# A change to a kernel

A Trainium2 kernel in raw Bass for eight cores. Each change is traced through the code before it is run; then its result is given, and at the end why.

## The inputs

From the reference program:

~~~python
D_MODEL = 1024
BATCH = 1
SEQ = 1024
DEPTH = 1
CHUNK = 64
MEM_LEN = 256
Q_BLOCK = 128
FOX_HEADS = 8
FOX_HEAD_DIM = 64
FOX_WIDTH = FOX_HEADS * FOX_HEAD_DIM
FORGET_BIAS = 2.0
SSM_GROUP = 16
SSM_WIDTH = 512
SSM_GROUPS = SSM_WIDTH // SSM_GROUP
SSM_STATE = 64
DT_MIN = 1e-3
DT_MAX = 1e-1
CA_HEADS = 8
CA_HEAD_DIM = 64
CA_WIDTH = CA_HEADS * CA_HEAD_DIM
CA_LEFT_CHUNKS = 8
CA_BAND = (CA_LEFT_CHUNKS + 1) * CHUNK
REL_MIN = -(CHUNK - 1)
REL_MAX = 4 * CHUNK
N_REL = REL_MAX - REL_MIN + 1
N_BRANCH = 3
XA_HEADS = 4
XA_HEAD_DIM = D_MODEL // XA_HEADS
D_FF = 2816
CONV_WIDTH = 3
DN_ALPHA = (2 * DEPTH) ** 0.25
DN_BETA = (8 * DEPTH) ** -0.25
LN_EPS = 1e-5
NEG_INF = -1e30
_SPLITS = (FOX_WIDTH, FOX_WIDTH, FOX_WIDTH, FOX_HEADS, SSM_WIDTH,
           CA_WIDTH, CA_WIDTH, CA_WIDTH, D_MODEL, D_MODEL, D_MODEL)
N_IN = sum(_SPLITS)
kernel_name = "hybrid_fox_s5_chunkattn_deepnorm"
~~~

The reference program's inputs, by name, type and shape, before any split over the cores:

~~~text
x: float32 [1, 1024, 1024]
mem: float32 [1, 256, 1024]
w_in: float32 [1, 1024, 6664]
b_in: float32 [1, 6664]
ssm_lambda_re: float32 [1, 32, 64]
ssm_lambda_im: float32 [1, 32, 64]
ssm_log_dt: float32 [1, 32]
ssm_b_re: float32 [1, 32, 64, 16]
ssm_b_im: float32 [1, 32, 64, 16]
ssm_c_re: float32 [1, 32, 16, 64]
ssm_c_im: float32 [1, 32, 16, 64]
ssm_d: float32 [1, 512]
ca_rel_bias: float32 [1, 8, 320]
w_fox_o: float32 [1, 512, 1024]
w_ssm_glu: float32 [1, 512, 2048]
w_ca_o: float32 [1, 512, 1024]
w_o: float32 [1, 1024, 1024]
xa_wq: float32 [1, 1024, 1024]
xa_wkv: float32 [1, 1024, 2048]
xa_wo: float32 [1, 1024, 1024]
ffn_w_up: float32 [1, 1024, 5632]
ffn_conv_w: float32 [1, 3, 2816]
ffn_conv_b: float32 [1, 2816]
ffn_w_down: float32 [1, 2816, 1024]
ln_g: float32 [1, 3, 1024]
ln_b: float32 [1, 3, 1024]
~~~

## The kernel

This version passes the check below. Parts that the changes do not touch are left out, as marked.

~~~python
from contextlib import ExitStack
import concourse.bass as bass
from concourse import mybir
F32 = mybir.dt.float32
F32R = mybir.dt.float32r
BF16 = mybir.dt.bfloat16
ALU = mybir.AluOpType
ACT = mybir.ActivationFunctionType
AXX = mybir.AxisListType.X
CORES = 8
P = 128
D = 1024
S = 1024
KD = D // P
HALF = 512
HD = 64
HEADS = 8
PAIRS = HEADS // 2
QN = S // CORES
HALO = 2
OWN = QN + HALO
NX = S + HALO
PRIOR = NX - OWN
NPB = PRIOR // P
K0 = HALO
CA0 = NX - OWN - 8 * 64 - 64 + HALO
CAK = NX - CA0
CAQ = 640
CAH = 576
MEM = 256
XH_HEADS = 4
FF_TILES = 22
ALPHA = 2.0 ** 0.25
LN_EPS = 1e-5
DOUBLED = 2.0
EPS = (DOUBLED * DOUBLED * LN_EPS, LN_EPS)
NEG = -1e30
LOWEST = -3.0e38
TWO_PI = 6.283185307179586
RND = 12582912.0
PI_A = 6.28125
PI_B = 1014.0 / 2 ** 19
PI_C = TWO_PI - PI_A - PI_B
ST = 16
NPRM = 17
VN = 132
PC = 4 * 256
STAGES = (("su", 2), ("fk", 2), ("fv", 2), ("ck", 2), ("cv", 2), ("fq", 2), ("cq", 2), ("gs", 4),
# ... lines 49 to 55 left out
NA = SLOT0["fq"]
RAW_A = 2
RING = 4
PAIR_LIST = []
# ... lines 60 to 70 left out
PAIR_PIECE = {m: pcs for m, (_, _, pcs) in enumerate(PAIR_LIST)}
STAGE_PAIRS = {n: [m for m, (s, _, _) in enumerate(PAIR_LIST) if s == n] for n, _ in STAGES[5:]}
SLOT_END = {q // 2: m for m, pcs in PAIR_PIECE.items() for q in pcs}
LO_POOL = [2, 3]
def ring_place(q):
    return q % RING
def lo_count(q):
    return sum((k in LO_POOL) == (q in LO_POOL) for k in range(q + 1))
EXTRA_HOMES = ((8, PAIR0["km"] - 1), (9, PAIR0["km"] - 1), (10, PAIR0["km"] - 1), (11, PAIR0["km"] - 1),
               (12, PAIR0["vl"]), (13, PAIR0["xo"]))
def homes():
    place, gate = {n: n % RAW_A for n in range(NA)}, {}
    free = [(-1, b) for b in range(8)] + sorted((m, b) for b, m in EXTRA_HOMES)
    for n in range(NA, N_SLOTS):
        gate[n], place[n] = free.pop(0)
        free = sorted(free + [(SLOT_END[n], place[n])])
    return place, gate
HOME, HOME_GATE = homes()
def pair_bank(m):
    name, j, _ = PAIR_LIST[m]
    if name == "vl":
        return 2
    if name in ("up", "down"):
        return 4 + (m - PAIR0["up"]) % 4
    return 4 + m % 2
PAIR_BANK = [pair_bank(m) for m in range(len(PAIR_LIST))]
PAIR_BEFORE = [max((k for k in range(m) if PAIR_BANK[k] == PAIR_BANK[m]), default=None)
               for m in range(len(PAIR_LIST))]
ACT_EMPTIES = ("fq", "cq", "gs", "gate", "km", "vm", "vl", "xq")
def emptied_count(m):
    act = PAIR_LIST[m][0] in ACT_EMPTIES
    return sum((PAIR_LIST[k][0] in ACT_EMPTIES) == act for k in range(m + 1))
T_BANK = (2, 6)
X_BANK, XT_BANK, XV_BANK = (0, 1, 4, 5, 6), (7, 6), (0, 1)
CK_CHUNK = CAK // 2
BLOCKS = []
# ... lines 107 to 113 left out
    BLOCKS += [(SLOT0["ck"] + _s, "ck", 2 * _s + f, c) for f in range(2) for c in range(2)]
for _s in range(2):
    BLOCKS += [(SLOT0["cv"] + _s, "cv", _s, b) for b in range(6)]
FIRST = {}
for _j, (_s, _, _, _) in enumerate(BLOCKS):
    FIRST.setdefault(_s, _j)
N_BLOCKS = len(BLOCKS)
EARLY_BLOCKS = 2
SCAN_LAG = 3
TABLE_GROUPS = ST // 2
TURN_AFTER = {FIRST[SLOT0["fk"] + 1] + _h: range(4 * _h, 4 * _h + 4) for _h in range(2)}
G_AFTER = {}
for _t, _b in enumerate([1, 1, 2, 2, 3, 3] + [4, 4, 5, 6, 7, 8, 9, 10, 10, 11]):
    G_AFTER.setdefault(FIRST[SLOT0["fk"] + 1] + _b, []).append(_t)
assert FIRST[SLOT0["fv"]] == FIRST[SLOT0["fk"] + 1] + 4
SCAN_AFTER = {FIRST[SLOT0["fv"] + 1] + 4 + 5 * k // 4: k for k in range(ST + SCAN_LAG)}
UNITS = [("fox", -1)] + [("fox", h) for h in range(HEADS)] + [("ca", -1)] + [("ca", h) for h in range(HEADS)]
N_UNITS = len(UNITS)
FIRST_FILL = STAGE_PAIRS["gs"][0]
_fill = STAGE_PAIRS["gs"][1:] + STAGE_PAIRS["glu"] + STAGE_PAIRS["gate"] + STAGE_PAIRS["foxo"][:2]
FILL_COUNT = (N_UNITS - 1) * [1] + [4]
assert len(FILL_COUNT) == N_UNITS and sum(FILL_COUNT) == len(_fill)
FILL = [_fill[sum(FILL_COUNT[:u]):sum(FILL_COUNT[:u + 1])] for u in range(N_UNITS)]
B_COL = {"fk": 0, "ck": 4, "fv": 8, "cv": 12, "su": 16, "fq": 20, "cq": 24, "gate": 28}
N_SMALL = 15
EXP_STEP, SIN_STEP = 4, 15
def gate_tile(m):
    stage, j, _ = PAIR_LIST[m]
    return KD + 2 * j if stage == "gs" or j >= 4 else 2 * j
def unit_width(u):
    kind, h = UNITS[u]
    return S if kind == "fox" else CAH if h < 0 else CAQ
def turns(u):
    kind, h = UNITS[u]
    if kind == "fox":
        cols = [(P * b, b) for b in range(8)]
    elif h < 0:
        cols = [(0, 0)] + [(64 + P * b, b + 1) for b in range(4)]
    else:
        cols = [(P * b, b) for b in range(5)]
    return [cols[:4], cols[4:]]
def hybrid_layer(nc, xT, x_own, memT, w_slots, w_ff, b_ff, b_cols, su_bias, valid_u, valid_k, fox_halo_mask,
                 ca_mask, ca_halo_mask, halo_on, g_row, b_row, back_count, lam_re, lam_im, log_dt, b_re, b_im, c_re, c_im,
                 ssm_d, rel, rel_halo, conv, ln_cols, cum_scratch, out):
    with ExitStack() as ctx:
        sem = lambda name: ctx.enter_context(nc.semaphore(name))
        base, KB = 16512, 1024
        def at(name, kb, cols, dt=F32):
            return nc.alloc_sbuf_tensor_at(name, [P, cols], dt, offset=base + int(kb * KB))
        XH, XL = at("XH", 0, KD * NX, F32R), at("XL", 32.25, KD * NX, F32R)
        WH, WL = at("WH", 80.5, RING * PC, F32R), at("WL", 96.5, RING * PC, F32R)
        KTF, VF = at("KTF", 112.5, PAIRS * S), at("VF", 128.5, 8 * HALF)
        KTC, VC = at("KTC", 144.5, PAIRS * CAK), at("VC", 155.5, 6 * HALF)
        VT = at("VT", 167.5, ST * 2 * VN)
        XRAW = at("XRAW", 112.5, KD * NX)
        TT_ = at("TT", 120.5, ST * 2 * P)
        DBL = at("DBL", 128.5, 2 * ST * 64)
        BTMP = at("BTMP", 136.5, 256)
        TJ = at("TJ", 128.5, ST * 2 * P)
        BRAW, CRAW, BBAR = at("BRAW", 167.5, 512), at("CRAW", 169.5, 512), at("BBAR", 171.5, 512)
        FFB, FFE = at("FFB", 173.5, S), at("FFE", 177.5, S)
        UTOK = at("UTOK", 144.5, NPB * HALF)
        WFFH, WFFL = at("WFFH", 159, KD * P, F32R), at("WFFL", 163, KD * P, F32R)
        MG_ = at("MAGS", 159, ST * P)
        R12 = at("R12", 159, 2 * ST * 2 * NPB)
        ZZ = at("ZZ", 161, 2 * ST * NPB)
        SS = at("SS", 162.5, 2 * ST * NPB)
        HT_ = at("HORNER", 164, 2 * ST * NPB)
        IDN, ONES = at("IDN", 184, P), at("ONES", 184.5, P)
        IDB, CMB = at("IDB", 185, P, BF16), at("CMB", 185.25, P, BF16)
        BC, WARM = at("BC", 185.5, 52), at("WARM", 185.71875, 1)
        CONV, LNC = at("CONV", 185.75, FF_TILES * 4), at("LNC", 186.125, 4 * KD)
        DC = at("DC", 186.375, 8)
        MX = at("MX", 186.5, 8)
        UOWN = at("UOWN", 186.5625, PAIRS * OWN)
        PRM = at("PRM", 188.625, ST * NPRM)
        SP = at("SP", 189.75, 24 * ST)
        BT, CT = at("BT", 191.25, 4 * 256), at("CT", 195.25, ST * 64)
        BP = at("BP", 199.25, 2 * 512)
        GT = at("GT", 203.25, 2 * 448)
        VK8 = at("VK8", 203.25, S)
        VROW, SUB = at("VROW", 203.25, PRIOR), at("SUB", 191.25, HALF)
        BACKN = at("BACKN", 167, P)
        WFF = at("WFF", 207.25, 64)
        T4, YG = at("T4", 199.25, 4 * OWN), at("YG", 201.3125, 4 * OWN)
        P4, HH = at("P4", 203.375, 4 * OWN), at("HH", 205.4375, 4 * OWN)
        RAWS = [at(f"RAW{b}", kb, 2048) for b, kb in enumerate(
            (64.5, 72.5, 80.5, 96.5, 88.5, 104.5, 0, 8, 175.75, 189, 133.5, 141.5, 167.5, 16))]
        SB = at("SB", 16, 2 * S)
        MB = at("MB", 24, 2 * S)
        PT = at("PT", 32, 2 * 8 * OWN)
        SBH, MBH = at("SBH", 40.25, S), at("MBH", 44.25, S)
        HT = at("HT", 48.25, 2 * P)
        GATES = at("GATES", 49.5, 24 * OWN)
        TG = at("TG", 62, 2 * 2 * OWN)
        QF, QC = at("QF", 175.75, PAIRS * OWN), at("QC", 177.8125, PAIRS * OWN)
        OF, OC = at("OF", 179.875, PAIRS * OWN), at("OC", 181.9375, PAIRS * OWN)
        XRES = at("XRES", 201.25, KD * OWN)
        QBD = {"fox": at("QBDF", 205.3125, 64), "ca": at("QBDC", 205.5625, 64)}
        CAM, CAMH = at("CAM", 193, CAQ), at("CAMH", 195.5, CAH)
        MGD = at("MGD", 112.5, KD * OWN)
        RT, SQ = at("RT", 125, KD * OWN), at("SQ", 129.25, KD * OWN)
        MRAW = at("MRAW", 167.5, KD * MEM)
        KM, VM = at("KM", 157.5, KD * MEM), at("VM", 16, 2 * D)
        QX, OXP = at("QX", 24.25, KD * OWN), at("OXP", 28.5, KD * OWN)
        SX, PTX = at("SX", 57, XH_HEADS * MEM), at("PTX", 39, 2 * 2 * OWN)
        MXX = at("MXX", 56, 4 * (XH_HEADS + 1))
        SXH, HTX = at("SXH", 41.25, MEM), at("HTX", 42.25, 2 * 8)
        QBX = at("QBX", 42.5, 64)
        XF = at("XF", 44.5, KD * OWN)
        LNT = at("LNT", 49.5, 4 * OWN)
        HP = at("HP", 112.5, FF_TILES * QN)
        CV, GL = at("CV", 62, 2 * QN), at("GL", 63, 2 * QN)
        YT, XFT = at("YT", 149.5, D), at("XFT", 153.5, D)
        GROW, BROW = at("GROW", 157.5, D), at("BROW", 161.5, D)
        STATS = at("STATS", 56.25, 4 * 6 + 8)
        PS = ctx.enter_context(nc.psum_tensor("PS", [P, 8 * HALF], F32))
        bank = lambda b: PS[:, b * HALF:(b + 1) * HALF]
        v3 = lambda t, k, n: t[:, :].rearrange("p (k n) -> p k n", k=k)
        v4 = lambda t, k, c, n: t[:, :].rearrange("p (k c n) -> p k c n", k=k, c=c)
# ... lines 234 to 236 left out
        uown, qf, qc, of, oc = (v3(t, PAIRS, OWN) for t in (UOWN, QF, QC, OF, OC))
        rt, sq, xf, qx, mgd, xres = (v3(t, KD, OWN) for t in (RT, SQ, XF, QX, MGD, XRES))
        ktf, ktc, vf, vc = v3(KTF, PAIRS, S), v3(KTC, PAIRS, CAK), v3(VF, 8, HALF), v3(VC, 6, HALF)
        pt = v4(PT, 2, 8, OWN)
        vt = v4(VT, ST, 2, VN)
        utok = v3(UTOK, NPB, HALF)
        pair_out = lambda m, w=OWN: bank(PAIR_BANK[m])[:, 0:2 * w].rearrange("p (f n) -> p f n", f=2)
        def wh(q):
            return WH[:, ring_place(q) * PC:(ring_place(q) + 1) * PC]
        def wl(q):
            return WL[:, ring_place(q) * PC:(ring_place(q) + 1) * PC]
        def loads_before(n):
            return sum(HOME[k] == HOME[n] for k in range(n + 1))
        def raw_piece(q):
            return RAWS[HOME[q // 2]][:, q % 2 * PC:(q % 2 + 1) * PC]
        params, wff_loaded, sub_loaded = sem("params_loaded"), sem("ff_weights_loaded"), sem("su_bias_loaded")
        xraw = [sem(f"x_loaded{k}") for k in range(KD)]
        x_hi, x_lo, wff_hi, wff_lo = sem("x_hi"), sem("x_lo"), sem("ff_hi"), sem("ff_lo")
        raw = [sem(f"w_loaded{b}") for b in range(len(RAWS))]
        w_hi, w_lo, w_lo_pool = sem("w_hi"), sem("w_lo"), sem("w_lo_pool")
        pair_done, pr_act, pr_dve = sem("pair_done"), sem("pair_emptied_by_act"), sem("pair_emptied_by_dve")
        pool_set, wff_clear, consts = sem("pool_set"), sem("ff_weights_cleared"), sem("consts_built")
        su, sa = sem("setup_dve"), sem("setup_act")
        ff_done, cum_out = sem("forget_logits_done"), sem("cum_stored")
        blk_done, blk_free = sem("block_done"), sem("block_copied")
        bt_turned, bt_copied = sem("bt_turned"), sem("bt_copied")
# ... lines 263 to 265 left out
        bu, turned, yadd, scanned, back, h_ready, ch, y_done = (
            sem("scan_" + n) for n in ("bu", "turned", "yadd", "scanned", "back", "state", "ch", "y_done"))
        xres_loaded = sem("own_x_loaded")
        qbd_ready = sem("q_halo_ready")
        glu_sig = sem("glu_sigmoid")
# ... lines 271 to 293 left out
        def last_block(n):
            return FIRST.get(n + 1, N_BLOCKS) - 1
        def split_hi(act, q):
            n, h = divmod(q, 2)
            if h == 0:
                act.wait_ge(raw[HOME[n]], 16 * loads_before(n))
                if q >= RING:
                    act.wait_ge(blk_done, last_block(n - RING // 2) + 1)
            act.activation(wh(q), raw_piece(q), ACT.Copy).then_inc(w_hi, 1)
        def split_lo(eng, q):
            eng.wait_ge(w_hi, q + 1)
            eng.tensor_tensor(wl(q), raw_piece(q), wh(q).bitcast(F32),
                              ALU.subtract).then_inc(w_lo_pool if q in LO_POOL else w_lo, 1)
        def wait_lo(eng, q):
            eng.wait_ge(w_lo_pool if q in LO_POOL else w_lo, lo_count(q))
        def emptied(m):
            return (pr_act if PAIR_LIST[m][0] in ACT_EMPTIES else pr_dve), emptied_count(m)
        def wait_banks(eng, m):
            if PAIR_BEFORE[m] is not None:
                eng.wait_ge(*emptied(PAIR_BEFORE[m]))
        def wait_loaded(pe, m):
            for n in sorted({q // 2 for q in PAIR_PIECE[m]}):
                pe.wait_ge(raw[HOME[n]], 16 * loads_before(n))
        def wait_pair(eng, m):
            eng.wait_ge(pair_done, m + 1)
# ... lines 319 to 331 left out
        def pe_block(pe, j):
# ... lines 333 to 336 left out
            if j >= 4:
                pe.wait_ge(blk_free, j - 3)
            dst = bank(j % 4)
            for k in range(KD):
                q, kk = 2 * s + k // 4, k % 4
                if kind in ("u", "fv", "cv"):
                    p0 = {"u": P * b, "fv": K0 + P * b, "cv": CA0 + (64 + P * (b - 1) if b else 0)}[kind]
                    w = slice(kk * 256, kk * 256 + 256)
                    for x_, w_ in ((xh, wh), (xh, wl), (xl, wh)):
                        mm = pe.matmul(dst[:, 0:256], x_[:, k, p0:p0 + P], w_(q)[:, w],
                                       start=(k == 0 and x_ is xh and w_ is wh),
                                       stop=(k == KD - 1 and x_ is xl and kind != "u"))
                else:
                    p0, n = {"o": (PRIOR, OWN), "fk": (K0 + HALF * b, HALF),
                             "ck": (CA0 + CK_CHUNK * b, CK_CHUNK)}[kind]
                    w = slice(kk * 256 + a % 2 * P, kk * 256 + a % 2 * P + P)
                    for i, (w_, x_) in enumerate(((wh, xh), (wh, xl), (wl, xh))):
                        mm = pe.matmul(dst[:, 0:n], w_(q)[:, w], x_[:, k, p0:p0 + n],
                                       start=(k == 0 and i == 0), stop=(k == KD - 1 and i == 2))
            if kind == "u":
                pe.wait_ge(sub_loaded, 32)
                mm = pe.matmul(dst[:, 0:256], VROW[32:33, P * b:P * b + P], SUB[32:33, 256 * a:256 * a + 256],
                               start=False, stop=True)
            mm.then_inc(blk_done, 1)
        def act_block(act, j):
            s, kind, a, b = BLOCKS[j]
            src = bank(j % 4)
            act.wait_ge(blk_done, j + 1)
            if kind in ("u", "fv", "cv"):
                dst = {"u": utok, "fv": vf, "cv": vc}[kind][:, b, 256 * a:256 * a + 256]
                act.activation(dst, src[:, 0:256], ACT.Copy).then_inc(blk_free, 1)
            else:
                dst, n, scale, col = {"o": (uown[:, a, :], OWN, 1.0, "su"),
                                      "fk": (ktf[:, a, HALF * b:HALF * b + HALF], HALF, 0.125, "fk"),
                                      "ck": (ktc[:, a, CK_CHUNK * b:CK_CHUNK * (b + 1)], CK_CHUNK, 0.125,
                                             "ck")}[kind]
                c = B_COL[col] + a
                act.activation(dst, src[:, 0:n], ACT.Identity, bias=BC[:, c:c + 1],
                               scale=scale).then_inc(blk_free, 1)
        def pe_prior(pe, t):
            pe.wait_ge(tj_copied, TABLE_GROUPS)
            if t >= 2:
                pe.wait_ge(g_used, t - 1)
            pe.wait_ge(blk_free, 2 * (NPB + 2))
            for c in range(2):
                mm = pe.matmul(bank(4 + t % 2)[:, c * 32 * NPB:(c + 1) * 32 * NPB],
                               TJ[:, (2 * t + c) * P:(2 * t + c + 1) * P], utok[:, :, 32 * t:32 * t + 32],
                               start=True, stop=True)
            mm.then_inc(g_done, 1)
        def dve_prior(dve, t):
# ... lines 387 to 400 left out
        def pe_scan_in(pe, k):
            i, tau = divmod(k, 4)
            r = slice(32 * tau, 32 * tau + 32)
            pe.wait_ge(bt_copied, 2)
            pe.wait_ge(h0, 1)
            if k:
                pe.wait_ge(turned, k)
            for m in range(2):
                mm = pe.matmul(bank(6)[:, m * OWN:(m + 1) * OWN], BT[r, i * 256 + m * P:i * 256 + (m + 1) * P],
                               uown[r, i, :], start=True, stop=True)
            mm.then_inc(bu, 1)
        def pe_scan_out(pe, k):
            i, tau = divmod(k, 4)
            pe.wait_ge(h_ready, k + 1)
            if i and tau == 0:
                pe.wait_ge(y_done, i)
            for m in range(2):
                h_at = (k % 2) * 2 * OWN + m * OWN
                mm = pe.matmul(bank(7)[32 * tau:32 * tau + 32, 0:OWN],
                               CT[:, k * 64 + m * 32:k * 64 + m * 32 + 32], HH[:, h_at:h_at + OWN],
                               start=(m == 0), stop=(m == 1))
            mm.then_inc(ch, 1)
# ... lines 423 to 460 left out
        def pool_scan(pool, k):
            if k < ST:
                g = k % 2 * 2 * OWN
                t4 = lambda m: T4[:, m * OWN:(m + 1) * OWN]
                pool.wait_ge(turned, k + 1)
                if k >= 2:
                    pool.wait_ge(back, k - 1)
                pool.tensor_tensor(YG[:, g:g + OWN], t4(0), t4(1), ALU.add).then_inc(yadd, 1)
                pool.tensor_tensor(YG[:, g + OWN:g + 2 * OWN], t4(3), t4(2), ALU.subtract).then_inc(yadd, 1)
            if k:
                j = k - 1
                h = j % 2 * 2 * OWN
                p4 = lambda m: P4[:, m * OWN:(m + 1) * OWN]
                pool.wait_ge(back, j + 1)
                if j >= 2:
                    pool.wait_ge(ch, j - 1)
                pool.tensor_tensor(HH[:, h:h + OWN], p4(0), p4(1), ALU.subtract)
                pool.tensor_tensor(HH[:, h + OWN:h + 2 * OWN], p4(2), p4(3), ALU.add).then_inc(h_ready, 1)
        head_index = lambda u: u - 1 if UNITS[u][0] == "fox" else u - 2
        unit_of_head = lambda v: v + 1 if v < HEADS else v + 2
        def score_rows(u):
            return slice(0, 16) if UNITS[u][1] < 0 else slice(0, P)
        def prob_tile(u):
            return SBH[:, :] if UNITS[u][1] < 0 else SB[:, head_index(u) % 2 * S:(head_index(u) % 2 + 1) * S]
# ... lines 485 to 508 left out
        def pe_turn(pe, u, g):
            if g == 0:
                pe.wait_ge(p_ready, u + 1)
            if u:
                pe.wait_ge(t_copied, 2 * u - 1 + g)
            src = prob_tile(u)
            for i, (col, _) in enumerate(turns(u)[g]):
                mm = pe.transpose(bank(T_BANK[g])[:, i * P:(i + 1) * P], src[:, col:col + P], IDN[:, :])
            mm.then_inc(t_ready, 1)
        def act_turn(act, u, g):
# ... lines 519 to 523 left out
            if h < 0:
                c0 = (0 if kind == "fox" else P) + 16 * b0
                act.activation(HT[:, c0:c0 + 16 * n].rearrange("p (b q) -> p b q", q=16), src[:, :, 0:16],
                               ACT.Copy).then_inc(t_copied, 1)
            else:
                v = head_index(u)
                if g == 0 and v >= 2:
                    act.wait_ge(pv, v - 1)
                act.activation(pt[:, v % 2, b0:b0 + n, HALO:OWN], src, ACT.Copy).then_inc(t_copied, 1)
        def pool_halo_cols(pool, v):
            kind, h = UNITS[unit_of_head(v)]
            pool.wait_ge(t_copied, 2 if kind == "fox" else 2 * (HEADS + 2))
            if v >= 2:
                pool.wait_ge(pv, v - 1)
            c0, n, b0 = (0, 8, 0) if kind == "fox" else (P, 4, 1)
            src = HT[:, c0 + 16 * b0:c0 + 16 * (b0 + n)].rearrange("p (b q h) -> p b q h", q=HALO, h=HEADS)
            pool.tensor_copy(pt[:, v % 2, 0:n, 0:HALO], src[:, :, :, h]).then_inc(ht_copied, 1)
# ... lines 541 to 566 left out
        def act_values(act, u):
            kind, h = UNITS[u]
            if h < 0 or h % 2 == 0:
                return
            v = head_index(u)
            i, p = v // 2, h // 2
            act.wait_ge(pv, v + 1)
            dst, c = (of, B_COL["fv"] + p) if kind == "fox" else (oc, B_COL["cv"] + p)
            act.activation(dst[:, p, :], bank(3)[:, 0:OWN], ACT.Identity,
                           bias=BC[:, c:c + 1]).then_inc(o_copied, 1)
# ... lines 577 to 596 left out
        def act_exp(act, u):
            n, b, r = unit_width(u), u % 2, score_rows(u)
            x = prob_tile(u)[r, 0:n]
            act.wait_ge(nmax, u + 1)
            act.activation(x, x, ACT.Exp, bias=MX[r, 2 + b:3 + b],
                           accum_out=MX[r, 4 + b:5 + b]).then_inc(exp_done, 1)
        def dve_normalise(dve, u):
            n, b, r = unit_width(u), u % 2, score_rows(u)
            x = prob_tile(u)[r, 0:n]
            dve.wait_ge(exp_done, u + 1)
            dve.reciprocal(MX[r, 6 + b:7 + b], MX[r, 4 + b:5 + b]).then_inc(rsum, 1)
            dve.wait_ge(rsum, u + 1)
            dve.tensor_scalar(x, x, MX[r, 6 + b:7 + b], None, ALU.mult).then_inc(p_ready, 1)
        def pe_sums(pe, dst, src, w, ready, done):
            pe.wait_ge(*ready)
            for k in range(KD):
                mm = pe.matmul(dst[:, 0:w], ONES[:, :], src[:, k, :], start=(k == 0), stop=(k == KD - 1))
            mm.then_inc(done, 1)
        halves_of = lambda h: slice(4 * h, 4 * h + 4)
        def pe_variance(pe, which, x2, w):
            ln = lns[which]
            for k in range(KD):
                if k % 4 == 0:
                    pe.wait_ge(ln["squared"], k // 4 + 1)
                mm = pe.matmul(bank(1)[:, 0:w], ONES[:, :], x2[:, k, :], start=(k == 0), stop=(k == KD - 1))
            mm.then_inc(ln["var"], 1)
        def pe_ln(pe, which, x, x2, w, ready):
            pe_sums(pe, bank(0), x, w, ready, lns[which]["mean"])
            pe_variance(pe, which, x2, w)
        def dve_ln_begin(dve, which, x, w):
            ln = lns[which]
            dve.wait_ge(ln["mean"], 1)
            for h in range(2):
                dve.tensor_tensor(x[:, halves_of(h), :], x[:, halves_of(h), :],
                                  bank(0)[:, 0:w].unsqueeze(1).to_broadcast([P, 4, w]),
                                  ALU.subtract).then_inc(ln["centred"], 1)
        def dve_ln_end(dve, which, x, y, w, chain):
            ln = lns[which]
# ... lines 635 to 650 left out
        def ln_col(which, c, k):
            return LNC[:, (2 * which + c) * KD + k:(2 * which + c) * KD + k + 1]
        def ln_normalise(eng, which, x, w, h):
            return eng.tensor_tensor(x[:, halves_of(h), :], x[:, halves_of(h), :],
                                     LNT[:, 2 * OWN:2 * OWN + w].unsqueeze(1).to_broadcast([P, 4, w]), ALU.mult)
        def pool_ln_end(pool, which, x, w):
            pool.wait_ge(lns[which]["rstd"], 1)
            ln_normalise(pool, which, x, w, 1).then_inc(lns[which]["normed"], 1)
        def act_ln_begin(act, which, x, x2, w):
            ln = lns[which]
            act.activation(WARM[:, :], DC[:, 5:6], ACT.Sqrt)
            for h in range(2):
                act.wait_ge(ln["centred"], h + 1)
                act.activation(x2[:, halves_of(h), :], x[:, halves_of(h), :], ACT.Square).then_inc(
                    ln["squared"], 1)
        def act_ln_sqrt(act, which, w):
            ln = lns[which]
            act.wait_ge(ln["veps"], 1)
            act.activation(LNT[:, OWN:OWN + w], LNT[:, 0:w], ACT.Sqrt).then_inc(ln["sqrt"], 1)
        def act_ln_scale(act, which, x, y, w):
            ln = lns[which]
            act.wait_ge(ln["normed"], 1)
            for k in range(4, KD):
                act.activation(y[:, k, :], x[:, k, :], ACT.Identity, bias=ln_col(which, 1, k),
                               scale=ln_col(which, 0, k)).then_inc(ln["scaled"], 1)
        def dve_ln_mask(dve):
            ln = lns[1]
            for h in range(2):
                ks = halves_of(h)
                dve.wait_ge(*((ln["scaled"], 4) if h else (ln["scaled0"], 1)))
                dve.tensor_scalar(xf[:, ks, 0:HALO], xf[:, ks, 0:HALO], DC[:, 6:7], None,
                                  ALU.mult).then_inc(ln["masked"], 1)
# ... lines 683 to 687 left out
        def pe_x_scores(pe, u):
            if u == 0:
                pe.wait_ge(xa["q_halo"], 1)
            chunks = range(KD) if u == 0 else range(2 * u - 2, 2 * u)
            for c in chunks:
                q = QBX[:, 8 * c:8 * c + 8] if u == 0 else qx[:, c, HALO:OWN]
                mm = pe.matmul(bank(X_BANK[u])[x_rows(u), 0:MEM], q, km[:, c, :], start=(c == chunks[0]),
                               stop=(c == chunks[-1]))
            mm.then_inc(xa["s"], 1)
        def dve_x_max(dve, u):
            r = x_rows(u)
            dve.wait_ge(xa["s"], u + 1)
            dve.reduce_max(x_col(r, 0, u), bank(X_BANK[u])[r, 0:MEM], AXX).then_inc(xa["max"], 1)
            dve.wait_ge(xa["max"], u + 1)
            dve.tensor_scalar(x_col(r, 1, u), x_col(r, 0, u), -1.0, None, ALU.mult).then_inc(xa["nmax"], 1)
        def act_x_exp(act, u):
            r = x_rows(u)
            act.wait_ge(xa["nmax"], u + 1)
            act.activation(x_prob(u)[r, :], bank(X_BANK[u])[r, 0:MEM], ACT.Exp, bias=x_col(r, 1, u),
                           accum_out=x_col(r, 2, u)).then_inc(xa["exp"], 1)
        def dve_x_normalise(dve, u):
            r = x_rows(u)
            dve.wait_ge(xa["exp"], u + 1)
            dve.reciprocal(x_col(r, 3, u), x_col(r, 2, u)).then_inc(xa["rsum"], 1)
            dve.wait_ge(xa["rsum"], u + 1)
            x = x_prob(u)[r, :]
            dve.tensor_scalar(x, x, x_col(r, 3, u), None, ALU.mult).then_inc(xa["p"], 1)
        def pe_x_turn(pe, u):
            pe.wait_ge(xa["p"], u + 1)
            if u == 1:
                pe.wait_ge(xa["exp"], XH_HEADS + 1)
            if u >= 2:
                pe.wait_ge(xa["copied"], u - 1)
            for c in range(2):
                mm = pe.transpose(bank(XT_BANK[u % 2])[:, c * P:(c + 1) * P], x_prob(u)[:, c * P:(c + 1) * P], IDN[:, :])
            mm.then_inc(xa["t"], 1)
        def act_x_turn(act, u):
            src = bank(XT_BANK[u % 2])[:, 0:2 * P].rearrange("p (b q) -> p b q", q=P)
            act.wait_ge(xa["t"], u + 1)
            if u == 0:
                act.activation(HTX[:, :].rearrange("p (b q) -> p b q", b=2), src[:, :, 0:2 * XH_HEADS],
                               ACT.Copy).then_inc(xa["copied"], 1)
            else:
                if u >= 3:
                    act.wait_ge(xa["pv"], u - 2)
                act.activation(ptx[:, (u - 1) % 2, :, HALO:OWN], src, ACT.Copy).then_inc(xa["copied"], 1)
        x_out = lambda h: bank(XV_BANK[h % 2]).rearrange("p (c n) -> p c n", c=2)[:, :, 0:OWN]
        def pe_x_values(pe, h):
# ... lines 736 to 747 left out
        def act_x_values(act, h):
            act.wait_ge(xa["pv"], h + 1)
            act.activation(oxp[:, 2 * h:2 * h + 2, :], x_out(h), ACT.Copy).then_inc(xa["out"], 1)
        quarter = lambda t, j: t[:, j * 256:(j + 1) * 256]
        stat = lambda j: STATS[:, 24 + j:25 + j]
        def pe_turn_residual(pe):
            pe.wait_ge(lns[1]["masked"], 2)
            for k in range(KD):
                mm = pe.transpose(bank(2 + k // 4)[:, k % 4 * P:(k % 4 + 1) * P], xf[:, k, HALO:OWN], IDN[:, :])
                if k % 4 == 3:
                    mm.then_inc(ln3["turned"], 1)
        def act_residual(act):
            for h in range(2):
                act.wait_ge(ln3["turned"], h + 1)
                act.activation(XFT[:, h * HALF:(h + 1) * HALF], bank(2 + h), ACT.Copy).then_inc(ln3["copied"], 1)
        def pe_down(pe, m):
            wait_banks(pe, m)
            wait_loaded(pe, m)
            dst = bank(PAIR_BANK[m])[:, 0:256]
            for k in range(FF_TILES):
                pe.wait_ge(*emptied(STAGE_PAIRS["up"][k]))
                w = raw_piece(PAIR_PIECE[m][k // 4])
                mm = pe.matmul(dst, hp[:, k, :], w[:, k % 4 * 256:(k % 4 + 1) * 256], start=(k == 0),
                               stop=(k == FF_TILES - 1))
            mm.then_inc(pair_done, 1)
        def dve_down(dve, m):
            j = m - PAIR0["down"]
            if j == 0:
                dve.wait_ge(ln3["copied"], 2)
            wait_pair(dve, m)
            dve.scalar_tensor_tensor(quarter(YT, j), quarter(XFT, j), ALPHA, bank(PAIR_BANK[m])[:, 0:256],
                                     ALU.mult, ALU.add).then_inc(pr_dve, 1)
            dve.wait_ge(*emptied(m))
            dve.bn_stats(STATS[:, 6 * j:6 * j + 6], quarter(YT, j)).then_inc(ln3["stats"], 1)
# ... lines 782 to 797 left out
        def act_rows(act):
            act.wait_ge(ln3["step"], 1)
            act.activation(stat(3), stat(2), ACT.Sqrt).then_inc(ln3["sqrt"], 1)
            act.wait_ge(ln3["ready"], 1)
            for j in range(4):
                act.activation(quarter(YT, j), quarter(YT, j), ACT.Identity, bias=stat(6),
                               scale=stat(4)).then_inc(ln3["normed"], 1)
        def pool_rows(pool):
            pool.wait_ge(ln3["params"], 32)
            for j in range(4):
                pool.wait_ge(ln3["scaled"], j + 1)
                pool.tensor_tensor(quarter(YT, j), quarter(YT, j), quarter(BROW, j), ALU.add).then_inc(
                    ln3["shifted"], 1)
        block = ctx.enter_context(nc.Block())
        @block.sync
        def _(sp_):
            def load(n):
                if n < NA:
                    if n >= RAW_A:
                        for h in range(2):
                            wait_lo(sp_, 2 * (n - RAW_A) + h)
                elif HOME_GATE[n] >= 0:
                    sp_.wait_ge(pair_done, HOME_GATE[n] + 1)
                elif HOME[n] < RAW_A:
                    for h in range(2):
                        wait_lo(sp_, 2 * (NA - RAW_A + HOME[n]) + h)
                elif HOME[n] < 4:
                    sp_.wait_ge(blk_done, last_block(NA - 2) + 1)
                else:
                    sp_.wait_ge(blk_done, N_BLOCKS)
                sp_.dma_start(RAWS[HOME[n]][:, :], w_slots[n]).then_inc(raw[HOME[n]], 16)
            for k in range(KD):
                sp_.dma_start(XRAW[:, k * NX:(k + 1) * NX], xT[k]).then_inc(xraw[k], 16)
            for n in range(2):
                load(n)
            sp_.dma_start(VROW[32:33, :], valid_u).then_inc(sub_loaded, 16)
            sp_.dma_start(SUB[32:33, :], su_bias).then_inc(sub_loaded, 16)
            small = ((SP[:, 0:16], lam_re), (SP[:, 16:32], lam_im), (SP[:, 32:48], log_dt),
                     (BRAW[:, 0:256], b_re), (BRAW[:, 256:512], b_im),
                     (CRAW[:, 0:256], c_re), (CRAW[:, 256:512], c_im),
                     (DC[:, 0:4], ssm_d), (DC[0:8, 4:5], b_ff), (DC[:, 6:7], halo_on), (BC[:, :], b_cols),
                     (CONV[:, :], conv), (LNC[:, :], ln_cols), (BACKN[:, :], back_count), (VK8[0:8, :], valid_k))
            assert len(small) == N_SMALL
            for dst, src in small:
                sp_.dma_start(dst, src).then_inc(params, 16)
            for n in range(2, N_SLOTS):
                load(n)
            for j in range(4):
                sp_.wait_ge(ln3["shifted"], j + 1)
                sp_.dma_start(out[:, j * 256:(j + 1) * 256], quarter(YT, j)).then_inc(out_stored, 16)
            sp_.wait_ge(out_stored, 64)
        @block.gpsimd
        def _(pool):
# ... lines 851 to 862 left out
                               base=0, pattern=[[-1, P]], channel_multiplier=1)
            pool.affine_select(out=CMB[:, :], in_=CMB[:, :], compare_op=ALU.is_ge, fill=NEG,
                               base=0, pattern=[[-1, P]], channel_multiplier=1).then_inc(consts, 1)
            for q in LO_POOL:
                split_lo(pool, q)
            pool.wait_ge(cum_ready, 1)
            pool.dma_start(cum_scratch, FFE[0:8, :]).then_inc(cum_out, 16)
            for k in range(ST + 1):
                pool_scan(pool, k)
            pool.wait_ge(y_done, PAIRS)
            pool.dma_start(CAM[:, :], ca_mask).then_inc(masks_in, 16)
            pool.dma_start(CAMH[0:16, :], ca_halo_mask).then_inc(masks_in, 16)
            pool.dma_start(XRES[:, :].rearrange("p (k t) -> p k t", k=KD),
                           x_own.rearrange("k p t -> p k t")).then_inc(xres_loaded, 16)
            pool.memset(QBD["fox"][:, :], 0.0)
            pool.memset(QBD["ca"][:, :], 0.0).then_inc(pool_set, 1)
            pool.dma_start(MRAW[:, :].rearrange("p (k t) -> p k t", k=KD),
                           memT.rearrange("k p t -> p k t")).then_inc(mem_loaded, 16)
            pool.wait_ge(blk_done, N_BLOCKS)
            pool.memset(SBH[:, :], 0.0).then_inc(pool_set, 1)
            pool.wait_ge(cum_out, 16)
            for q in range(HALO):
                pool.dma_start(MBH[8 * q:8 * q + 8, :], cum_scratch).then_inc(halo_in, 16)
            pool.dma_start(MB[0:16, S:2 * S], fox_halo_mask).then_inc(halo_in, 16)
            def rows(v):
# ... lines 888 to 893 left out
                else:
                    pool.dma_start(MB[:, b * S:b * S + CAQ], rel[v - HEADS]).then_inc(mb_ca[b], 16)
                    pool.wait_ge(masks_in, 32)
                    pool.wait_ge(mb_ca[b], 16 * ((v - HEADS) // 2 + 1))
                    pool.tensor_tensor(MB[:, b * S:b * S + CAQ], MB[:, b * S:b * S + CAQ], CAM[:, :],
                                       ALU.add).then_inc(ca_ready, 1)
            rows(0)
# ... lines 901 to 904 left out
            pool.wait_ge(s_sum, 1)
            pool.dma_start(MBH[0:16, 0:CAH], rel_halo).then_inc(halo_in, 16)
            pool.wait_ge(halo_in, 64)
            pool.wait_ge(masks_in, 32)
# ... lines 909 to 928 left out
                pool.tensor_copy(ptx[:, h % 2, :, 0:HALO], src[:, :, :, h]).then_inc(xa["halo_cols"], 1)
            pool.wait_ge(xa["s"], XH_HEADS + 1)
            for dst, src in ((GROW, g_row), (BROW, b_row)):
                pool.dma_start(dst[:, :], src.partition_broadcast(P)).then_inc(ln3["params"], 16)
            pool_ln_end(pool, 1, rt, OWN)
            pool_rows(pool)
        @block.scalar
        def _(act):
            act.dma_start(WFF[:, :], w_ff).then_inc(wff_loaded, 16)
            act.wait_ge(wff_loaded, 16)
            act.wait_ge(wff_clear, 1)
            act.activation(v3(WFFH, KD, P)[:, :, 0:8], v3(WFF, KD, 8), ACT.Copy).then_inc(wff_hi, 1)
            for k in range(KD):
                act.wait_ge(xraw[k], 16)
                act.activation(xh[:, k, :], XRAW[:, k * NX:(k + 1) * NX], ACT.Copy).then_inc(x_hi, 1)
            for q in range(RING):
                split_hi(act, q)
            act.wait_ge(params, 16 * N_SMALL)
            act.activation(spv(4), spv(2), ACT.Exp).then_inc(sa, 1)
            act.wait_ge(su, EXP_STEP)
            act.activation(spv(6), spv(5), ACT.Exp).then_inc(sa, 1)
            act.activation(spv(23), spv(5), ACT.Exp, scale=float(P)).then_inc(sa, 1)
            act.wait_ge(ff_done, 1)
            for t in range(ST):
                ex = act.activation(MG_[:, t * P:(t + 1) * P], BACKN[:, :], ACT.Exp,
                                    scale=spv(5)[:, t:t + 1])
            ex.then_inc(mags, 1)
# ... lines 956 to 964 left out
            def copy_bt():
                for c in range(2):
                    act.wait_ge(bt_turned, c + 1)
                    act.activation(BT[:, c * HALF:(c + 1) * HALF], bank(6 + c), ACT.Copy).then_inc(bt_copied, 1)
            def copy_table(n):
                g = TABLE_GROUPS - 1 - n
                act.wait_ge(tt_turned, n + 1)
                act.activation(TJ[:, g * HALF:(g + 1) * HALF], bank(4 + n % 4), ACT.Copy).then_inc(tj_copied, 1)
            for j in range(EARLY_BLOCKS, N_BLOCKS):
                s = BLOCKS[j][0]
# ... lines 975 to 985 left out
            def after_pair(m):
# ... lines 987 to 1006 left out
                elif stage == "km":
                    act.activation(km[:, two, :], ps, ACT.Copy, scale=0.0625).then_inc(pr_act, 1)
                elif stage == "xq":
                    act.activation(qx[:, two, :], ps, ACT.Copy).then_inc(pr_act, 1)
                else:
                    c = j + (len(STAGE_PAIRS["vm"]) if stage == "vl" else 0)
                    act.activation(vm[:, :, c * 256:(c + 1) * 256], ps, ACT.Copy).then_inc(pr_act, 1)
            for m in STAGE_PAIRS["fq"] + STAGE_PAIRS["cq"]:
                after_pair(m)
# ... lines 1016 to 1057 left out
        def _(pe):
            pe.wait_ge(wff_lo, 1)
            for k in range(KD):
                pe.wait_ge(x_lo, k + 1)
                for i, (w_, x_) in enumerate(((WFFH, xh), (WFFH, xl), (WFFL, xh))):
                    for t in range(2):
# ... lines 1064 to 1067 left out
            for j in range(N_BLOCKS):
# ... lines 1069 to 1093 left out
                if k is not None:
                    if k >= SCAN_LAG:
                        pe_scan_out(pe, k - SCAN_LAG)
                    if k < ST:
                        pe_scan_in(pe, k)
            pe.wait_ge(xres_loaded, 16)
            for m in STAGE_PAIRS["fq"] + STAGE_PAIRS["cq"]:
                pe_pair(pe, m, xres)
# ... lines 1102 to 1129 left out
            def memory_pair(m):
                dst = pair_out(m, 256)
                wait_banks(pe, m)
                wait_loaded(pe, m)
                for f in range(2):
                    for k in range(KD):
                        w = raw_piece(PAIR_PIECE[m][k // 4])[:, k % 4 * 256:(k % 4 + 1) * 256]
                        fs = slice(f * P, (f + 1) * P)
                        a, b = (w[:, fs], mraw[:, k, :]) if PAIR_LIST[m][0] == "km" else (mraw[:, k, fs], w)
                        mm = pe.matmul(dst[:, f, :], a, b, start=(k == 0), stop=(k == KD - 1))
                mm.then_inc(pair_done, 1)
# ... lines 1141 to 1173 left out
        def _(dve):
            count = {"su": 0, "dv": 0}
            def link(ins):
                count["su"] += 1
                ins.then_inc(su, 1)
                dve.wait_ge(su, count["su"])
            def chain(ins):
                count["dv"] += 1
                ins.then_inc(dv, 1)
                dve.wait_ge(dv, count["dv"])
            v = spv
            E = lambda c, m: PRM[:, :].rearrange("p (t n) -> p t n", n=NPRM)[:, :, 8 * c + m]
            Eb = lambda c, m, n: PRM[:, :].rearrange("p (t n) -> p t n", n=NPRM)[
                :, :, 8 * c + m:8 * c + m + 1].to_broadcast([P, ST, n])
            TT, TS, STT = dve.tensor_tensor, dve.tensor_scalar, dve.scalar_tensor_tensor
            dve.wait_ge(wff_hi, 1)
            TT(v3(WFFL, KD, P)[:, :, 0:8], v3(WFF, KD, 8), v3(WFFH, KD, P)[:, :, 0:8].bitcast(F32),
               ALU.subtract).then_inc(wff_lo, 1)
            for k in range(KD):
                dve.wait_ge(x_hi, k + 1)
                TT(xl[:, k, :], XRAW[:, k * NX:(k + 1) * NX], xh[:, k, :].bitcast(F32),
                   ALU.subtract).then_inc(x_lo, 1)
            for q in range(RING):
                if q not in LO_POOL:
                    split_lo(dve, q)
            link(dve.memset(DC[:, 5:6], 1.0))
            dve.wait_ge(params, 16 * N_SMALL)
            link(TS(BC[:, 0:8], BC[:, 0:8], 0.125, None, ALU.mult))
            TS(BC[:, 28:52], BC[:, 28:52], 0.5, None, ALU.mult)
            link(TS(v(3), v(0), -1e-4, None, ALU.min))
            dve.wait_ge(sa, 1)
            link(TT(v(5), v(3), v(4), ALU.mult))
            assert count["su"] == EXP_STEP, count
            link(TT(v(7), v(1), v(4), ALU.mult))
            link(TS(v(8), v(7), 1.0 / TWO_PI, RND, ALU.mult, ALU.add))
# ... lines 1209 to 1216 left out
            link(TS(v(10), v(10), 0.0, None, ALU.max))
            assert count["su"] == SIN_STEP, count
            dve.wait_ge(ff_done, 1)
            for t in range(2):
                TS(FFB[0:8, t * HALF:(t + 1) * HALF], bank(4 + t)[0:8, :], DC[0:8, 4:5], None,
                   ALU.add).then_inc(ffs, 1)
            dve.wait_ge(ffs, 2)
# ... lines 1224 to 1228 left out
            def unit(c, s):
                TT(v(16), c, c, ALU.mult)
                link(TT(v(17), s, s, ALU.mult))
                link(TT(v(16), v(16), v(17), ALU.add))
                link(TS(v(16), v(16), -0.5, 1.5, ALU.mult, ALU.add))
                TT(c, c, v(16), ALU.mult)
                link(TT(s, s, v(16), ALU.mult))
# ... lines 1236 to 1292 left out
            def forget_sums():
                link(TS(FFB[0:8, :], FFB[0:8, :], 0.0, None, ALU.min))
                dve.wait_ge(ffa, 2)
                link(TT(FFB[0:8, :], FFB[0:8, :], FFE[0:8, :], ALU.subtract))
                link(dve.tensor_tensor_scan(FFE[0:8, :], DC[0:8, 5:6].to_broadcast([8, S]),
                                            FFB[0:8, :], 0.0, ALU.mult, ALU.subtract))
                TT(FFE[0:8, :], FFE[0:8, :], VK8[0:8, :], ALU.add).then_inc(cum_ready, 1)
# ... lines 1300 to 1379 left out
            def halo_queries(kind, q):
                dve.wait_ge(*emptied(PAIR0["fq" if kind == "fox" else "cq"] + 1))
                for h in range(HEADS):
                    p, hh = divmod(h, 2)
                    r = slice(HD * hh, HD * hh + HD)
                    cp = dve.tensor_copy(QBD[kind][r, 16 * p + h:16 * p + h + 9:8], q[r, p, 0:HALO])
                cp.then_inc(qbd_ready, 1)
# ... lines 1387 to 1439 left out
def kernel(**inputs):
# ... lines 1441 to 1447 left out
    part = {n: (w_in[:, a:b], b_in[a:b]) for n, a, b in
            zip(("fq", "fk", "fv", "ff", "su", "cq", "ck", "cv", "gate"), cuts, cuts[1:])}
    def piece(w, k, c):
        rows = w[k * P:(k + 4) * P, c]
        full = np.zeros((4 * P, 256), f32)
        full[:len(rows)] = rows
        return full.reshape(4, P, 256).transpose(1, 0, 2).reshape(P, PC)
# ... lines 1455 to 1482 left out
    shared = {
# ... lines 1484 to 1488 left out
        "back_count": np.tile(np.arange(P - 1, -1, -1, dtype=f32), (P, 1)),
# ... lines 1490 to 1503 left out
    for c in range(CORES):
# ... lines 1505 to 1511 left out
        arrays = {
            **shared, "xT": window.reshape(KD, P, NX), "x_own": window[:, PRIOR:].reshape(KD, P, OWN),
            "valid_u": (token[:PRIOR] >= 0).astype(f32).reshape(1, -1),
            "valid_k": np.tile(hide(token[K0:] >= 0), (HEADS, 1)),
# ... lines 1516 to 1521 left out
    args = {k[3:]: nc.dram_tensor(k, a.shape, mybir.dt.from_np(a.dtype), kind="ExternalInput").ap()
            for k, a in maps[0].items()}
    args["cum_scratch"] = nc.dram_tensor("cum_scratch", (8, S), F32, kind="Internal").ap()
    args["out"] = nc.dram_tensor("out_dram", (QN, D), F32, kind="ExternalOutput").ap()
# ... lines 1526 to 1529 left out
~~~

## The check

Each version is built for the chip and then run in the instruction-level simulator with its race detector on. The run must end, and the outputs must be finite and agree with the reference within bounds. A version can fail by a data race, a semaphore race, a deadlock, NaN or inf, wrong values, a read of memory that it has not written, or a refusal by the build. The simulator fills memory that was never written with NaN and refuses most reads of bytes that still belong to an earlier tile.

## Change 1, to the kernel above

~~~diff
--- before.py
+++ after.py
@@ -120,6 +120,8 @@
 N_BLOCKS = len(BLOCKS)
 EARLY_BLOCKS = 2
 SCAN_LAG = 3
+XRES_TILES = 4
+assert KD * OWN <= XRES_TILES * 2 * VN
 TABLE_GROUPS = ST // 2
 TURN_AFTER = {FIRST[SLOT0["fk"] + 1] + _h: range(4 * _h, 4 * _h + 4) for _h in range(2)}
 G_AFTER = {}
@@ -193,12 +195,13 @@
         GT = at("GT", 203.25, 2 * 448)
         VK8 = at("VK8", 203.25, S)
         VROW, SUB = at("VROW", 203.25, PRIOR), at("SUB", 191.25, HALF)
+        VROWR, SUBH, SUBL = at("VROWR", 138, PRIOR, F32R), at("SUBH", 193.25, HALF, F32R), at("SUBL", 141.5, HALF, F32R)
         BACKN = at("BACKN", 167, P)
         WFF = at("WFF", 207.25, 64)
         T4, YG = at("T4", 199.25, 4 * OWN), at("YG", 201.3125, 4 * OWN)
         P4, HH = at("P4", 203.375, 4 * OWN), at("HH", 205.4375, 4 * OWN)
         RAWS = [at(f"RAW{b}", kb, 2048) for b, kb in enumerate(
-            (64.5, 72.5, 80.5, 96.5, 88.5, 104.5, 0, 8, 175.75, 189, 133.5, 141.5, 167.5, 16))]
+            (64.5, 72.5, 80.5, 96.5, 88.5, 104.5, 0, 8, 175.75, 189, 133.5, 141.5, 197, 16))]
         SB = at("SB", 16, 2 * S)
         MB = at("MB", 24, 2 * S)
         PT = at("PT", 32, 2 * 8 * OWN)
@@ -208,12 +211,12 @@
         TG = at("TG", 62, 2 * 2 * OWN)
         QF, QC = at("QF", 175.75, PAIRS * OWN), at("QC", 177.8125, PAIRS * OWN)
         OF, OC = at("OF", 179.875, PAIRS * OWN), at("OC", 181.9375, PAIRS * OWN)
-        XRES = at("XRES", 201.25, KD * OWN)
+        XRES = at("XRES", 167.5, KD * OWN)
         QBD = {"fox": at("QBDF", 205.3125, 64), "ca": at("QBDC", 205.5625, 64)}
-        CAM, CAMH = at("CAM", 193, CAQ), at("CAMH", 195.5, CAH)
+        CAM, CAMH = at("CAM", 188.75, CAQ), at("CAMH", 191.25, CAH)
         MGD = at("MGD", 112.5, KD * OWN)
         RT, SQ = at("RT", 125, KD * OWN), at("SQ", 129.25, KD * OWN)
-        MRAW = at("MRAW", 167.5, KD * MEM)
+        MRAW = at("MRAW", 197, KD * MEM)
         KM, VM = at("KM", 157.5, KD * MEM), at("VM", 16, 2 * D)
         QX, OXP = at("QX", 24.25, KD * OWN), at("OXP", 28.5, KD * OWN)
         SX, PTX = at("SX", 57, XH_HEADS * MEM), at("PTX", 39, 2 * 2 * OWN)
@@ -250,6 +253,7 @@
         def raw_piece(q):
             return RAWS[HOME[q // 2]][:, q % 2 * PC:(q % 2 + 1) * PC]
         params, wff_loaded, sub_loaded = sem("params_loaded"), sem("ff_weights_loaded"), sem("su_bias_loaded")
+        sub_hi, sub_lo = sem("su_bias_hi"), sem("su_bias_lo")
         xraw = [sem(f"x_loaded{k}") for k in range(KD)]
         x_hi, x_lo, wff_hi, wff_lo = sem("x_hi"), sem("x_lo"), sem("ff_hi"), sem("ff_lo")
         raw = [sem(f"w_loaded{b}") for b in range(len(RAWS))]
@@ -354,9 +358,11 @@
                         mm = pe.matmul(dst[:, 0:n], w_(q)[:, w], x_[:, k, p0:p0 + n],
                                        start=(k == 0 and i == 0), stop=(k == KD - 1 and i == 2))
             if kind == "u":
-                pe.wait_ge(sub_loaded, 32)
-                mm = pe.matmul(dst[:, 0:256], VROW[32:33, P * b:P * b + P], SUB[32:33, 256 * a:256 * a + 256],
-                               start=False, stop=True)
+                pe.wait_ge(sub_hi, 2)
+                pe.wait_ge(sub_lo, 1)
+                for part in (SUBH, SUBL):
+                    mm = pe.matmul(dst[:, 0:256], VROWR[32:33, P * b:P * b + P], part[32:33, 256 * a:256 * a + 256],
+                                   start=False, stop=(part is SUBL))
             mm.then_inc(blk_done, 1)
         def act_block(act, j):
             s, kind, a, b = BLOCKS[j]
@@ -830,8 +836,6 @@
                 sp_.dma_start(XRAW[:, k * NX:(k + 1) * NX], xT[k]).then_inc(xraw[k], 16)
             for n in range(2):
                 load(n)
-            sp_.dma_start(VROW[32:33, :], valid_u).then_inc(sub_loaded, 16)
-            sp_.dma_start(SUB[32:33, :], su_bias).then_inc(sub_loaded, 16)
             small = ((SP[:, 0:16], lam_re), (SP[:, 16:32], lam_im), (SP[:, 32:48], log_dt),
                      (BRAW[:, 0:256], b_re), (BRAW[:, 256:512], b_im),
                      (CRAW[:, 0:256], c_re), (CRAW[:, 256:512], c_im),
@@ -869,11 +873,12 @@
             pool.dma_start(cum_scratch, FFE[0:8, :]).then_inc(cum_out, 16)
             for k in range(ST + 1):
                 pool_scan(pool, k)
+                if k == XRES_TILES:
+                    pool.dma_start(XRES[:, :].rearrange("p (k t) -> p k t", k=KD),
+                                   x_own.rearrange("k p t -> p k t")).then_inc(xres_loaded, 16)
             pool.wait_ge(y_done, PAIRS)
             pool.dma_start(CAM[:, :], ca_mask).then_inc(masks_in, 16)
             pool.dma_start(CAMH[0:16, :], ca_halo_mask).then_inc(masks_in, 16)
-            pool.dma_start(XRES[:, :].rearrange("p (k t) -> p k t", k=KD),
-                           x_own.rearrange("k p t -> p k t")).then_inc(xres_loaded, 16)
             pool.memset(QBD["fox"][:, :], 0.0)
             pool.memset(QBD["ca"][:, :], 0.0).then_inc(pool_set, 1)
             pool.dma_start(MRAW[:, :].rearrange("p (k t) -> p k t", k=KD),
@@ -935,6 +940,8 @@
         @block.scalar
         def _(act):
             act.dma_start(WFF[:, :], w_ff).then_inc(wff_loaded, 16)
+            act.dma_start(VROW[32:33, :], valid_u).then_inc(sub_loaded, 16)
+            act.dma_start(SUB[32:33, :], su_bias).then_inc(sub_loaded, 16)
             act.wait_ge(wff_loaded, 16)
             act.wait_ge(wff_clear, 1)
             act.activation(v3(WFFH, KD, P)[:, :, 0:8], v3(WFF, KD, 8), ACT.Copy).then_inc(wff_hi, 1)
@@ -943,6 +950,10 @@
                 act.activation(xh[:, k, :], XRAW[:, k * NX:(k + 1) * NX], ACT.Copy).then_inc(x_hi, 1)
             for q in range(RING):
                 split_hi(act, q)
+            act.wait_ge(sub_loaded, 32)
+            act.activation(SUBH[32:33, :], SUB[32:33, :], ACT.Copy).then_inc(sub_hi, 1)
+            act.wait_ge(x_lo, KD)
+            act.activation(VROWR[32:33, :], VROW[32:33, :], ACT.Copy).then_inc(sub_hi, 1)
             act.wait_ge(params, 16 * N_SMALL)
             act.activation(spv(4), spv(2), ACT.Exp).then_inc(sa, 1)
             act.wait_ge(su, EXP_STEP)
@@ -1196,6 +1207,9 @@
             for q in range(RING):
                 if q not in LO_POOL:
                     split_lo(dve, q)
+            dve.wait_ge(sub_hi, 1)
+            dve.wait_ge(x_lo, KD)
+            TT(SUBL[32:33, :], SUB[32:33, :], SUBH[32:33, :].bitcast(F32), ALU.subtract).then_inc(sub_lo, 1)
             link(dve.memset(DC[:, 5:6], 1.0))
             dve.wait_ge(params, 16 * N_SMALL)
             link(TS(BC[:, 0:8], BC[:, 0:8], 0.125, None, ALU.mult))
~~~

### Trace

**Step 1. The diff, in order.**
- `XRES_TILES = 4` and an assert on `KD * OWN` against `XRES_TILES * 2 * VN`.
- New `VROWR` (138), `SUBH` (193.25), `SUBL` (141.5), all F32R.
- `RAWS[12]` goes from 167.5 to 197.
- `XRES` goes from 201.25 to 167.5, `CAM`/`CAMH` from 193/195.5 to 188.75/191.25, `MRAW` from 167.5 to 197.
- New semaphores `sub_hi`, `sub_lo`.
- In `pe_block`, the fp32 bias matmul becomes two F32R matmuls with new waits.
- The `VROW` and `SUB` loads move from the SP queue to the ACT queue.
- The `XRES` load moves from after `y_done` to after `pool_scan(pool, 4)`.
- ACT gains two copies, DVE one subtraction.

**Step 2. Extents in KB above `base`.** `PRIOR` = 1026 - 130 = 896, so `VROWR` covers 138..141.5. `SUBL` covers 141.5..143.5 and `SUBH` 193.25..195.25. `XRES` is 1040 columns, 167.5..171.5625. `MRAW` and `RAWS[12]` are 197..205, `CAM` 188.75..191.25, `CAMH` 191.25..193.5. The top of the used space does not move. The assert reads 1040 <= 1056, which holds.

**Step 3. Do `VROWR` and `SUBL` overwrite `XRAW` while it is needed?** `XRAW` is 8208 columns, 112.5..144.5625, so both lie in it. ACT executes `act.wait_ge(x_lo, KD)` before writing `VROWR`. DVE executes `dve.wait_ge(x_lo, KD)` before `SUBL`. Each of the eight `x_lo` increments sits on a DVE read of `XRAW` that followed `dve.wait_ge(x_hi, k + 1)`, which covers ACT's read, which followed `xraw[k]`, which covers the DMA. At count 8 no access to `XRAW` is open.

**Step 4. Does a later buffer reach these rows before the last u block?** `DBL` ends at 136.5, `BTMP` at 137.5 and `TT_` at 136.5, all below 138. `TJ` spans 128.5..144.5. `copy_table(0)` takes g = 7 and writes 142.5..144.5, over `SUBL`; n = 1 writes 140.5..142.5, over both. Each waits `tt_turned`. `pe_prior` puts the su blocks at 2 * (7 + 2) = 18, indices 0..17. `TURN_AFTER` starts at `FIRST[SLOT0["fk"] + 1]`, beyond them. The Trainium skill, in "TensorE: Matmul & The Clock Gate", says matmuls start and end in program order, so the table turns finish after every bias matmul. The copies are ordered. `VF`, at 128.5..144.5, comes later still.

**Step 5. `SUBH` against `BT`.** `BT` is 191.25..195.25. `copy_bt` writes 191.25..193.25 for c = 0 (over `SUB`) and 193.25..195.25 for c = 1 (over `SUBH`). The place of the BT turns on PE is left out. The c = 0 copy must already follow the last bias matmul, which read `SUB` for both su slots; the c = 1 copy is later on ACT and waits `bt_turned` 2. The new readers of `SUB`, ACT and DVE, precede the bias matmuls through `sub_hi` and `sub_lo`. That order rests on a partly unseen placement, but no printed line opposes it.

**Step 6. Who writes the new operands, and are they legal?** `SUBH` and `VROWR` come from ACT copies into F32R tiles, `SUBL` from a DVE subtraction into an F32R tile, in the form of `split_hi` and `split_lo`. Only partition 32 is written and only 32:33 is read. PE waits `sub_hi` 2 and `sub_lo` 1 first. The DVE's two SBUF inputs both start at partition 32, so the two-quadrant hazard is absent. K is 1 on both operands at the same partition, N is 256, M is 128. Bits: the matmul at k = 0 has the only `start`; these two have `start=False`, and `stop` falls on `SUBL`. VROW is 0 or 1, so hi plus lo times the mask restores the bias. Whether F32R with one row at partition 32 meets a builder rule, the Trainium skill does not say.

**Step 7. Semaphores and cycles.** `sub_loaded` receives 16 + 16 and is waited at 32, the full total. Both `sub_hi` increments come from ACT, in FIFO order, and wait 1 needs only the first. ACT reaches `x_lo` 8 after issuing all `x_hi` and the four `split_hi`, so DVE can deliver `x_lo`. DVE's `sub_hi` 1 needs only ACT's copy, before any wait on `su`. PE's u wait needs both; neither ACT nor DVE has waited on a block by then. `ff_done` comes from the PE loop before the blocks. No cycle forms.

**Step 8. `VROW` and `SUB` destinations.** `VROW` covers 203.25..206.75 on partition 32. `VK8` shares columns but only `VK8[0:8, :]` is loaded. `GT` is written after a `pe_prior` result, behind the u blocks. No printed early write meets either row.

**Step 9. Does the early `XRES` DMA hit live `VT`?** `VT` is 167.5..184, 264 columns per tile. 1040 / 264 = 3.94, so tiles 0..3 only. In `pool_scan(pool, 4)`: waits `turned` 5, `back` 3, then j = 3 gives `back` 4 and `ch` 2. At k = 0 there is only `turned` 1; at k = 16 only `back` 16. The DMA is issued after `back` 4. Pool reads all four `P4` products after `back` j + 1, so that count means the tile's turning back is done; `turned` 5 means turning in is done through tile 4. `dve_scan` is left out, yet the sem meaning follows from those reads. `start_state` is left out too; `pe_scan_in` waits `h0` before any tile. Tile 4 starts at column 1056, beyond 1040, so later tiles keep their data.

**Step 10. `XRES` afterwards.** Other users of 167.5..171.5625: `BRAW`, `CRAW`, `BBAR` predate `VT`. `MRAW` and `RAWS[12]` have left. `BACKN` and `VC` end at 167.5, and `RAWS[8]` starts at 175.75. PE waits `xres_loaded` 16 before the fq pairs. The residual's reader meets no overwriter.

**Step 11. `MRAW` at 197..205.** It overlaps `CT` (to 199.25), `BP`, `T4`, `YG`, and part of `P4` and `GT`. Its DMA follows `pool.wait_ge(y_done, PAIRS)`. y_done 4 needs `ch` for all 16 tiles, so `CT` reads are finished; `ch` needs `h_ready`, hence `P4`; `back` lies behind the `YG` scan, and `yadd` behind the `T4` reads. `QBD` starts at 205.3125, above 205. `CAMH` now ends at 193.5. `RAWS[12]` has the same bytes as `MRAW` and keeps its gate at `PAIR0["vl"]`.

**Step 12. `CAM` and `CAMH`.** They overlap `PRM` (188.625..189.6875), `SP` (189.75..191.25) and `BT`. Their DMAs also follow `y_done` 4. BT's last read is behind `bu` and `turned`, and scan coefficients in `SP` behind `back`. `UOWN` ends at 188.59375, below 188.75. `RAWS[9]` at 189..197 overlaps them, as it overlapped the old places, and is gated at `PAIR0["km"] - 1`, after the units that consume the masks.

**Step 13. Weighing.** No fault follows from the printed lines. The riskiest new access is the `XRES` DMA over `VT` tiles 0..3 during the scan, closed by `pool.wait_ge(back, j + 1)` with j = 3. Next is `SUBL` inside `TJ`, closed by `tt_turned` in PE order. Residual risk lies in the left-out scan and table lines and in F32R at one row. The forecast is a pass.

Verdict before the run: it passes the check (chance of passing: 84 in 100).

### Result

The version passed the check. It also gave the right result on a Trainium2 chip.

## Why change 1 passed

A near version failed with a data race:

~~~text
RaceCondition: Single-core race (core 0)
WRITE(SUBL_98) without proper synchronization with prior op READ(XRAW_58) which is DVE instruction #9, but this WRITE is only synchronized with DVE instructions through #0.
Prior Instruction I-5201 : DVE TensorTensor wait:S[x_hi]>=8 out=[dt.float32r@XL_50_set+7182:[[8208, 128], [1, 1026]]] in=[dt.float32@XRAW_58_set+7182:[[8208, 128], [1, 1026]], dt.float32@XH_49_set+7182:[[8208, 128], [1, 1026]]] op=AluOpType.subtract  update:S[x_lo]++1
[cut]
~~~

From that version to this one:

~~~diff
--- before.py
+++ after.py
@@ -1209,4 +1209,5 @@
                     split_lo(dve, q)
             dve.wait_ge(sub_hi, 1)
+            dve.wait_ge(x_lo, KD)
             TT(SUBL[32:33, :], SUB[32:33, :], SUBH[32:33, :].bitcast(F32), ALU.subtract).then_inc(sub_lo, 1)
             link(dve.memset(DC[:, 5:6], 1.0))
~~~

The easiest place to break was `SUBL`, 141.5..143.5 KB above `base`, which lies inside `XRAW` (112.5..144.5625). Its bytes fall in the last slice, k = 7, at 140.55..144.5625. DVE itself reads that slice in the subtraction that writes `xl[:, 7, :]`, and later writes `SUBL`. The rule in the message is that a DVE write needs a proven completion of the earlier DVE read; queue order alone is not counted. `dve.wait_ge(x_lo, KD)` supplies that: all eight `x_lo` increments sit on those subtractions, so count 8 means that every read of `XRAW` has finished.

The near version lacks only this line. Its message names WRITE(`SUBL_98`) against READ(`XRAW_58`), instruction I-5201, `XRAW_58_set+7182`, which is 7 * 1026, slice 7. That read waits for `x_hi` 8 and increments `x_lo`. The remaining wait, `sub_hi` 1, comes from ACT's `SUBH` copy, issued before ACT waits for `x_lo`, so it carries no news of DVE's reads. The near version on a chip: not run.

`VROWR` has its own `act.wait_ge(x_lo, KD)`. The early `XRES` load covers columns of `VT` tiles 0 to 3 only, and follows `back` 4; the meaning of `back` rests partly on `dve_scan`, which is left out.

The trace in hindsight. Step 3 decided it: it names the `x_lo` wait that the near version lacks. One false step: step 9, "at k = 16 only `back` 16"; there j = 15, so `pool.wait_ge(ch, j - 1)` also waits for `ch` 14. The conclusion stands. Step 5 rested on the unseen place of the BT turns, steps 9, 11 and 12 on the left-out `dve_scan`. The pass settles, for the build, simulator and the chip run, that one-row F32R matmuls at partition 32 are accepted. It also shows that no race was reported for `SUBH` under `BT` or for `XRES` over `VT`.

To carry over. When a new tile is laid over a buffer that the same engine still reads, check before the write for a wait that proves those reads complete, or an explicit drain; the engine's program order does not satisfy the detector.
